# A change to a kernel

A Trainium2 kernel in raw Bass for eight cores. Each change is traced through the code before it is run; then its result is given, and at the end why.

## The inputs

From the reference program:

~~~python
D_MODEL = 1024
BATCH = 16
SEQ = 2048
DEPTH = 2
EPS = 1e-6
POOL_WINDOWS = (2, 4, 8, 16)
POOL_GROUPS = 4
POOL_DH = D_MODEL // 8
POOL_WIDTH = POOL_GROUPS * POOL_DH
CONV_WIDTH = D_MODEL // 2
CONV_K = 3
AB_IN = POOL_WIDTH + 3 * CONV_WIDTH
AB_OUT = POOL_WIDTH + CONV_WIDTH
SGU_CHUNK = 128
SGU_GROUPS = 4
SGU_DH = D_MODEL // 8
SGU_WIDTH = SGU_GROUPS * SGU_DH
SB_HEADS = 8
SB_DH = 64
SB_WIDTH = SB_HEADS * SB_DH
SB_BLOCK = 128
CD_IN = 2 * SGU_WIDTH + 3 * SB_WIDTH
CD_OUT = SGU_WIDTH + SB_WIDTH
D_FF = 4 * D_MODEL
N_AB = (DEPTH + 1) // 2
N_CD = DEPTH // 2
kernel_name = 'hybrid_pool_conv_sgu_stickbreak_trunk'
def setup_inputs(seed: int = 0) -> dict:
    key = jax.random.key(seed)
    ks = jax.random.split(key, 20)
    nrm = jax.random.normal
    f32 = jnp.float32
    res_scale = 1.0 / math.sqrt(2 * DEPTH)
    return {
        'x': nrm(ks[0], (BATCH, SEQ, D_MODEL), f32),
        'mix_norm_g': 1.0 + 0.01 * nrm(ks[1], (DEPTH, D_MODEL), f32),
        'mlp_norm_g': 1.0 + 0.01 * nrm(ks[2], (DEPTH, D_MODEL), f32),
        'ab_w_in': nrm(ks[3], (N_AB, D_MODEL, AB_IN), f32) * D_MODEL ** -0.5,
        'pool_w': nrm(ks[4], (N_AB, POOL_GROUPS, POOL_DH, POOL_DH), f32) * POOL_DH ** -0.5,
        'pool_scale': 1.0 + 0.02 * nrm(ks[5], (N_AB, POOL_GROUPS, POOL_DH), f32),
        'conv_w': nrm(ks[6], (N_AB, CONV_K, CONV_WIDTH), f32) * CONV_K ** -0.5,
        'conv_b': 0.01 * nrm(ks[7], (N_AB, CONV_WIDTH), f32),
        'ab_w_out': nrm(ks[8], (N_AB, AB_OUT, D_MODEL), f32) * AB_OUT ** -0.5 * res_scale,
        'cd_w_in': nrm(ks[9], (N_CD, D_MODEL, CD_IN), f32) * D_MODEL ** -0.5,
        'sgu_norm_g': 1.0 + 0.01 * nrm(ks[10], (N_CD, SGU_WIDTH), f32),
        'sgu_norm_b': 0.01 * nrm(ks[11], (N_CD, SGU_WIDTH), f32),
        'sgu_w': nrm(ks[12], (N_CD, SGU_GROUPS, SGU_CHUNK, SGU_CHUNK), f32) * SGU_CHUNK ** -0.5,
        'sgu_b': 1.0 + 0.01 * nrm(ks[13], (N_CD, SGU_GROUPS, SGU_CHUNK), f32),
        'cd_w_out': nrm(ks[14], (N_CD, CD_OUT, D_MODEL), f32) * CD_OUT ** -0.5 * res_scale,
        'mlp_w1': nrm(ks[15], (DEPTH, D_MODEL, D_FF), f32) * D_MODEL ** -0.5,
        'mlp_w2': nrm(ks[16], (DEPTH, D_FF, D_MODEL), f32) * D_FF ** -0.5 * res_scale,
        'final_norm_g': 1.0 + 0.01 * nrm(ks[17], (D_MODEL,), f32),
    }
~~~

## The kernel

This version passes the check below. Parts that the changes do not touch are left out, as marked.

~~~python
import contextlib
import numpy as np
import concourse.bass as bass
import concourse.mybir as mybir
from concourse.bass_utils import run_bass_kernel_spmd
F32 = mybir.dt.float32
BF16 = mybir.dt.bfloat16
AF = mybir.ActivationFunctionType
ALU = mybir.AluOpType
NCORES = 8
SEQ = 2048
D = 1024
NSEQ = 2
EPS = 1e-6
NEG = -30000.0
# ... lines 16 to 25 stand in the diff
VB = 0.0
GB = 0.0
SB = 0.0
TB = 0.0
WB = 10.0
HB = 0.0
# ... lines 32 to 35 left out
BANKS = {"g": (0, 1, 2, 3), "z": (4, 5), "pv": (6,), "n": (7,), "pool": (4, 5), "u": (0, 1, 2, 3), "d": (0, 1, 2, 3)}
# ... lines 37 to 63 left out
class T:
    __slots__ = ("w", "rs")
    def __init__(self):
        self.w = None
        self.rs = []
class Op:
    __slots__ = ("eng", "fn", "deps", "dma", "dur", "lat", "nbytes", "idx", "late", "start", "end",
                 "sig", "chan", "val", "val2", "vc", "waits", "succ", "npend", "ready", "aset", "boost", "tight")
# ... lines 72 to 81 left out
class Sched:
# ... lines 83 to 93 left out
    def op(self, eng, fn, rd=(), wr=(), dur=0.1, dma=None, nbytes=0, lat=0.0, aset=None, boost=0.0):
        o = Op()
        o.boost = boost
        o.tight = False
        o.eng = eng
        o.fn = fn
        o.dma = dma
        o.dur = dur
        o.lat = lat
        o.nbytes = nbytes
        o.aset = aset
        o.idx = len(self.ops)
        o.sig = dma is not None
        deps = {}
        for t in rd:
            if t.w is not None:
                deps[t.w] = 1
        for t in wr:
            if t.w is not None:
                deps[t.w] = 1
            for r in t.rs:
                deps[r] = 1
        o.deps = list(deps)
        for t in rd:
            t.rs.append(o)
        for t in wr:
            t.w = o
            t.rs = []
        self.ops.append(o)
        return o
# ... lines 124 to 173 left out
        aset = None
# ... lines 175 to 220 left out
    def place_waits(self):
# ... lines 222 to 225 left out
        for o in self.seq:
# ... lines 227 to 249 left out
            o.waits = list(best.values())
# ... lines 251 to 261 left out
    def prepare(self, nc, st, finals):
# ... lines 263 to 268 left out
        def run(name, eng):
            for o in self.by[name]:
# ... lines 271 to 274 left out
                if o.dma is not None:
                    ins.then_inc(dsem[o.dma], 16)
                elif o.sig:
                    ins.then_inc(esem[name], 1)
# ... lines 279 to 287 left out
        self.rs = []
class GOp:
    __slots__ = ("eng", "fn", "waits", "dma", "chan", "val", "sig", "vc", "idx", "val2")
class GSched:
# ... lines 292 to 304 left out
    def op(self, eng, fn, reads=(), writes=(), dma_key=None):
# ... lines 306 to 308 left out
        o.dma = dma_key is not None
        o.sig = o.dma
# ... lines 311 to 335 left out
        o.waits = list(best.values())
# ... lines 337 to 344 left out
        vc = dict(cur)
        vc[o.chan] = o.val
        o.vc = vc
# ... lines 348 to 354 left out
    def prepare(self, st, final_waits=()):
# ... lines 356 to 371 left out
        def run(engname, eng):
            for o in self.ops[engname]:
# ... lines 374 to 377 left out
                if o.sig:
                    if o.dma:
                        ins.then_inc(dsem[o.chan[1]], 16)
                    else:
                        ins.then_inc(esem[engname], 1)
# ... lines 383 to 394 left out
def _prep_weights(inp):
    blocks = []
# ... lines 397 to 438 left out
    cf = np.concatenate([
        gv, rc.reshape(128, 64),
        np.tile(inp["sgu_norm_g"][0].reshape(1, 512), (128, 1)),
        np.tile(inp["sgu_norm_b"][0].reshape(1, 512), (128, 1)),
        np.tile(inp["sgu_b"][0].reshape(1, 512), (128, 1)),
        np.full((128, 512), -0.5, np.float32),
    ], axis=1).astype(np.float32)
    j = np.arange(128)[:, None]
    k = np.arange(128)[None, :]
    ones = np.ones((128, 128), np.float32)
# ... lines 449 to 453 left out
    cb = np.concatenate([ones, ident, nui, nones, negm, poolw], axis=1).astype(np.float32)
# ... lines 455 to 458 left out
def _prep_new(inp):
    def col(v, n):
        return v.reshape(n, 128).T
    cf = np.zeros((128, 144), np.float32)
# ... lines 463 to 465 left out
    cf[:, 40:44] = inp["pool_scale"][0].T
    cf[:, 44:56] = inp["conv_w"][0].reshape(3, 4, 128).transpose(2, 0, 1).reshape(128, 12)
    cf[:, 56:60] = col(inp["conv_b"][0], 4)
    cf[:, 60] = EPS
    cf[:, 61:65] = col(inp["sgu_norm_g"][0], 4)
    cf[:, 65:69] = col(inp["sgu_norm_b"][0], 4)
    cf[:, 69] = -0.5
# ... lines 473 to 484 stand in the diff
        self.nseq = NSEQ
        self.nc = nc
        self.S = GSched(nc)
        self.xT, self.wblk, self.wmov, self.cf_d, self.cb_d, self.sg_d, self.oT = dram
        self.ps = ps
# ... lines 490 to 496 left out
    def sb(self, name, shape, dt, off=None):
# ... lines 498 to 500 left out
        nbytes = n * (4 if dt == F32 else 2)
        nbytes = (nbytes + 31) // 32 * 32
# ... lines 503 to 511 left out
        self.hT, _ = self.sb("hT", [128, 8, SEQ], F32)
        self.xn, _ = self.sb("xn", [128, 8, SEQ], BF16)
        self.mix, _ = self.sb("mix", [128, 8, SEQ], BF16)
        self.wring, _ = self.sb("wring", [128, GRING, 1024], BF16)
        self.cf, _ = self.sb("cfs", [128, 2176], F32)
        self.cb, _ = self.sb("cbs", [128, 1152], BF16)
        self.wmt, _ = self.sb("wmt", [128, 512], BF16)
        self.ms, _ = self.sb("ms", [128, 2, 512], F32)
# ... lines 520 to 534 left out
        self.pb, o = self.sb("pb", [128, SEQ], BF16, off=o)
# ... lines 536 to 538 left out
        self.rt = []
# ... lines 540 to 555 left out
        self.st6, o = self.sb("st6", [128, 4, 8], F32, off=o)
# ... lines 557 to 613 left out
        keep = self.scr_groups[self.scr_cur] if self.scr_cur is not None else []
        self.S.alias([t for t in cur if t not in keep], old)
        self.scr_cur = grp
    def bank(self):
        i = self.bank_rr
        self.bank_rr = (self.bank_rr + 1) % 8
        return i
# ... lines 621 to 660 left out
        S = self.S
# ... lines 662 to 676 left out
        S = self.S
        hT, ms, cf = self.hT, self.ms, self.cf
        sq = self.mix[:, 0:2, :].rearrange("p a (b n) -> p (a b) n", n=512)
        L_sq = [self.L_mix[c][t] for c in range(2) for t in range(4)]
        ones = self.cb[:, 0:128]
# ... lines 682 to 723 left out
    def mlp(self, l):
        S = self.S
        self.rmsnorm(8 + 16 * l)
        self.use_scratch("rt")
        rr = [0]
        for q in range(4):
            for j in range(8):
                def evac(t, bi, j=j):
                    ts = slice(t * 512, (t + 1) * 512)
                    r = rr[0] % 3
                    rr[0] += 1
                    S.op("act", lambda e: e.activation(out=self.rt[r][:], in_=self.bank_ap(bi), func=AF.Relu),
                         reads=[self.L_bank[bi]], writes=[self.L_rt[r]])
                    S.op("act", lambda e: e.activation(out=self.mix[:, j, ts], in_=self.rt[r][:], func=AF.Square),
                         reads=[self.L_rt[r]], writes=[self.L_mix[j][t]])
                self.proj_fm(self.xn, self.L_xn, evac)
            for c in range(8):
                def evac2(t, bi, c=c):
                    ts = slice(t * 512, (t + 1) * 512)
                    S.op("dve", lambda e: e.tensor_tensor(out=self.hT[:, c, ts], in0=self.bank_ap(bi),
                                                          in1=self.hT[:, c, ts], op=ALU.add),
                         reads=[self.L_bank[bi], self.L_h[c][t]], writes=[self.L_h[c][t]])
                self.proj_fm(self.mix, self.L_mix, evac2)
    def layer0(self):
        S = self.S
        cf = self.cf
# ... lines 750 to 752 left out
        T = SEQ
# ... lines 754 to 835 left out
        S = self.S
        cf = self.cf
# ... lines 838 to 911 left out
        ZB = [0, 1]
# ... lines 913 to 975 left out
    def att_item(self, a, ln, h, Tq, b, zi, avb):
        S = self.S
# ... lines 978 to 983 left out
        c0 = max(0, b - 4 * Tq) * 128
        q0 = Tq * 512 + c0
        q1 = (Tq + 1) * 512
        zb = 2 * zi + h
# ... lines 988 to 997 left out
        def zmm(pe, with_t):
# ... lines 999 to 1005 left out
            ins = None
            for i, (l, r) in enumerate(seq):
                ins = pe.matmul(out, lhsT=l, rhs=r, start=(i == 0), stop=(i == n - 1), skip_group_check=True)
            if diag:
                ins = pe.matmul(zp[:, c0:c0 + 128], lhsT=ident, rhs=negm, start=False, stop=True,
# ... lines 1011 to 1050 left out
        return self.S.prepare(st, final_waits=self.out_ops)
class Builder:
    def __init__(self, wseq=None):
        nc = self.nc = bass.Bass("TRN2", target_bir_lowering=False)
        self.S = Sched()
        self.xT = nc.dram_tensor("xT", [NSEQ, D, SEQ], F32, kind="ExternalInput").ap()
        self.wblk = nc.dram_tensor("wblk", [NBLK, 128, 1024], F32, kind="ExternalInput").ap()
        self.wmov = nc.dram_tensor("wmov", [2, 128, 4096], F32, kind="ExternalInput").ap()
        self.cf_d = nc.dram_tensor("cf", [128, 2176], F32, kind="ExternalInput").ap()
        self.cb_d = nc.dram_tensor("cb", [128, 1152], F32, kind="ExternalInput").ap()
# ... lines 1061 to 1070 stand in the diff
        self.oT = nc.dram_tensor("oT", [NSEQ, D, SEQ], F32, kind="ExternalOutput").ap()
        self.ps = [nc.alloc_psum_tensor("ps%d" % i, [128, 1024], F32) for i in range(4)]
        self.off = 16512
        self.lim = 229344
        self.recording = wseq is None
        self.wseq = [] if wseq is None else wseq
# ... lines 1077 to 1087 left out
    def sb(self, name, shape, dt, at=None):
# ... lines 1089 to 1091 left out
        nbytes = (n * (2 if dt == BF16 else 4) + 31) // 32 * 32
        if at is None:
            at = self.off
            self.off += nbytes
            assert self.off <= self.lim, (name, self.off)
        return self.nc.alloc_sbuf_tensor_at(name, list(shape), dt, offset=at), at, at + nbytes
    def alloc(self):
        nc = self.nc
        new = self.sb
        self.h = [new("h%d" % s, [128, 2, 8, 512], F32)[0] for s in range(2)]
        xn = [new("xn%d" % s, [128, 2, 8, 512], BF16) for s in range(2)]
        self.xn = [x[0] for x in xn]
        hid = [new("hid%d" % i, [128, 2, 8, 512], BF16) for i in range(2)]
        self.hid = [x[0] for x in hid]
        mx = [new("mix%d" % i, [128, 2, 8, 512], BF16) for i in range(2)]
# ... lines 1107 to 1127 stand in the diff
        self.K, _, at = new("K", [128, 4, 1024], BF16, at=at)
        self.V, _, at = new("V", [128, 8, 512], BF16, at=at)
        at = hid[0][1]
        self.XB, _, at = new("XB", [128, 1024], F32, at=at)
        self.PR, _, at = new("PR", [128, 1026], F32, at=at)
        self.Y, _, at = new("Y", [128, 1024], F32, at=at)
        self.PA, _, at = new("PA", [128, 1040], F32, at=at)
        self.X1, _, at = new("X1", [128, 1040], F32, at=at)
        self.X2, _, at = new("X2", [128, 1040], F32, at=at)
        self.pb, _, at = new("pb", [128, 1024], BF16, at=at)
        assert at <= hid[1][2]
        self.vnb = new("vnb", [128, 8, 512], BF16, at=hid[1][1])[0]
        self.sgst = new("sgst", [128, 1024], F32, at=tt_at)[0]
# ... lines 1141 to 1153 stand in the diff
        self.t_h = [[[T() for c in range(8)] for t in range(2)] for s in range(2)]
        self.t_xn = [[[T() for c in range(8)] for t in range(2)] for s in range(2)]
        self.t_hid = [[[T() for c in range(8)] for t in range(2)] for i in range(2)]
        self.t_mx = [[[T() for c in range(8)] for t in range(2)] for i in range(2)]
        self.t_ring = [T() for i in range(RING)]
        self.t_TT = [[T(), T()] for i in range(3)]
        self.t_Kh = T()
        self.t_Vh = T()
        self.t_cf, self.t_R, self.t_cb, self.t_wmt, self.t_fl, self.t_sg, self.t_ones, self.t_fm = T(), T(), T(), T(), T(), T(), T(), T()
        self.t_ms = [T(), T()]
        self.t_prh = [[T() for c in range(4)] for s in range(2)]
        self.t_pah = [[T() for c in range(4)] for s in range(2)]
        self.t_AT = [T() for i in range(NAT)]
        self.t_st6 = [T() for i in range(8)]
        self.t_K = [[T() for t in range(2)] for a in range(4)]
        self.t_V = [T() for n in range(8)]
        self.t_XB = [T(), T()]
        self.t_PR, self.t_Y, self.t_PA, self.t_X1, self.t_X2, self.t_pb = T(), T(), [T(), T(), T()], T(), T(), T()
        self.t_vnb = [T() for n in range(8)]
# ... lines 1173 to 1178 stand in the diff
    def mx_all(self, i):
        return [x for t in self.t_mx[i] for x in t]
    def xn_all(self, s):
        return [x for t in self.t_xn[s] for x in t]
    def conv_all(self):
        return self.t_XB + [self.t_PR, self.t_Y] + self.t_PA + [self.t_X1, self.t_X2, self.t_pb]
# ... lines 1185 to 1191 stand in the diff
        self.rr[kind] = i + 1
        return l[i % len(l)]
    def bap(self, i):
        return self.ps[i // 2][:, (i % 2) * 512:(i % 2) * 512 + 512]
    def size(self, key):
        return 2 if key[0] < 2 else (4 if key[2] == 0 else 3)
    def runs(self, pos, n):
        i = pos % RING
        if i + n <= RING:
            return [(i, 0, n)]
        return [(i, 0, RING - i), (0, RING - i, n)]
    def load(self, key, pos, n):
        kind, b, j = key
        S = self.S
        cast = False
        rd = []
        if kind == 2:
            src = self.wcm[b // 2][:, j * 2048:j * 2048 + n * 512]
            rd = self.t_wcm[b][j]
        elif key in self.t_wsc:
            src = self.wsc[b if kind == 0 else NBLK + 4 * b + j]
            rd = [self.t_wsc[key]]
        else:
            cast = True
            src = self.wblk[b] if kind == 0 else self.wmov[b][:, j * 1024:(j + 1) * 1024]
# ... lines 1217 to 1220 left out
        for i, a, e in self.runs(pos, n):
            w = e - a
            out = self.ring[:, i:i + w, :].rearrange("p a b -> p (a b)")
            S.op("pool", (lambda out, sr: (lambda eng: eng.dma_start(out=out, in_=sr)))(out, src[:, a * 512:e * 512]),
                 rd=rd, wr=[self.t_ring[x] for x in range(i, i + w)], dur=0.55, dma=("ring", i),
                 nbytes=w * (115000 if cast else 75000))
# ... lines 1227 to 1231 left out
    def store_ring(self, dst, i, w, t):
        src = self.ring[:, i:i + w, :].rearrange("p a b -> p (a b)")
# ... lines 1234 to 1264 left out
    def rs(self, p):
        return self.ring[:, p % RING, :]
    def rt(self, p):
        return self.t_ring[p % RING]
    def wk(self, pos, k):
        return self.ring[:, pos[k // 4] % RING, (k % 4) * 128:(k % 4) * 128 + 128]
    def mms(self, out, pairs, rd, wr, dur, skip=False):
        def fn(pe):
            ins = None
            n = len(pairs)
            for i, (l, r) in enumerate(pairs):
                ins = pe.matmul(out, lhsT=l, rhs=r, start=(i == 0), stop=(i == n - 1),
                                **({"skip_group_check": True} if skip else {}))
            return ins
        return self.S.op("pe", fn, rd=rd, wr=wr, dur=dur)
    def acc(self, out, l, r, start, stop, rd, wr, dur=0.22):
        return self.S.op("pe", lambda e: e.matmul(out, lhsT=l, rhs=r, start=start, stop=stop), rd=rd, wr=wr, dur=dur)
    def act(self, out, in_, func, rd, wr, n, aset=None, **kw):
        return self.S.op("act", lambda e: e.activation(out=out, in_=in_, func=func, **kw), rd=rd, wr=wr,
                         dur=0.17 + n * 0.00083, aset=aset)
    def tt(self, eng, out, a, b, op, rd, wr, dur):
        return self.S.op(eng, lambda e: e.tensor_tensor(out=out, in0=a, in1=b, op=op), rd=rd, wr=wr, dur=dur)
    def stt(self, out, a, sc, b, op0, op1, rd, wr, dur=0.8, eng="dve"):
        return self.S.op(eng, lambda e: e.scalar_tensor_tensor(out=out, in0=a, scalar=sc, in1=b, op0=op0, op1=op1),
                         rd=rd, wr=wr, dur=dur)
    def ts(self, eng, out, a, s1, s2, op0, op1, rd, wr, dur):
        kw = {} if op1 is None else {"op1": op1}
        return self.S.op(eng, lambda e: e.tensor_scalar(out=out, in0=a, scalar1=s1, scalar2=s2, op0=op0, **kw),
                         rd=rd, wr=wr, dur=dur)
    def cp(self, eng, out, a, rd, wr, dur):
        return self.S.op(eng, lambda e: e.tensor_copy(out=out, in_=a), rd=rd, wr=wr, dur=dur)
    def proj(self, key, src, t_src, evac, tiles=(0, 1), fine=False, hold=False, kind="g"):
# ... lines 1297 to 1313 left out
        S = self.S
# ... lines 1315 to 1358 left out
        TT, tT = self.TT, self.t_TT
# ... lines 1360 to 1420 left out
        m, tm = self.mx[0], self.t_mx[0]
        self.tsum(self.xn[s], self.t_xn[s], [m[:, 0, 0:4, :], m[:, 0, 4:8, :], m[:, 1, 0:4, :]],
                  [tm[0][0:4], [tm[0][4:6], tm[0][6:8]], [tm[1][0:2], tm[1][2:4]]])
    def up_strassen(self, s, base, q):
        X, tX = self.xn[s], self.t_xn[s]
        m, tm = self.mx[0], self.t_mx[0]
        hd, td = self.hid[q % 2], self.t_hid[q % 2]
        def group(g):
# ... lines 1429 to 1431 left out
            def prod(kind, hs, rhs, trhs, start, stop=True):
# ... lines 1433 to 1437 left out
                def fn(pe):
                    ins = None
                    for i, (l, r) in enumerate(pairs):
                        ins = pe.matmul(out, lhsT=l, rhs=r, start=start and i == 0, stop=(i == 3), skip_group_check=True)
# ... lines 1442 to 1493 left out
    def pairs(self, s, base, X, tX, eng, kind):
# ... lines 1495 to 1498 left out
        for c in range(0, 8, 2):
            steps += self.pair_std(base + c, s, c, X, tX, eng, kind)
        return [], steps
    def setup(self):
        S = self.S
        S.op("dve", lambda e: e.memset(self.ones[:], 1.0), wr=[self.t_ones], dur=0.1)
        S.op("sp", lambda e: e.dma_start(out=self.cf[:], in_=self.ncf_d), wr=[self.t_cf], dur=0.4, dma="cf", nbytes=73728,
             boost=1000.0)
        self.load_x(0, 0, (0,))
        self.load_x(0, 0, (1,), [self.t_h[0][0][5]])
        self.prefetch()
        S.op("pool", lambda e: e.dma_start(out=self.cb[:, 128:640], in_=self.ncb_d[:, 128:640]), rd=[self.t_h[0][1][5]],
# ... lines 1511 to 1519 stand in the diff
             dur=0.4, dma="bsb", nbytes=262144)
        self.tt("dve", self.wmt[:], self.sgst[:, 0:512], self.sgst[:, 512:1024], ALU.mult, [self.t_sg], [self.t_wmt], 0.7)
        S.alias([x for y in self.t_TT for x in y], [self.t_sg])
        bi = self.bank("n")
        self.mms(self.bap(bi), [(self.ones[:], self.wmt[:])], [self.t_ones, self.t_wmt], [self.t_bank[bi]], 0.3)
        ba = self.bap(bi)
        for g in range(4):
# ... lines 1527 to 1537 stand in the diff
        steps = []
        def squares(q):
            def f():
                r = range(q * 4, q * 4 + 4)
                self.act(xn[:, t, q * 4:q * 4 + 4, :], h[:, t, q * 4:q * 4 + 4, :], AF.Square,
                         [th[c] for c in r], [tx[c] for c in r], 2048)
            return f
        st = {}
        def sums():
            self.tt("dve", xn[:, t, 0:4, :], xn[:, t, 0:4, :], xn[:, t, 4:8, :], ALU.add, tx, tx[0:4], 1.22)
            self.tt("dve", xn[:, t, 0:2, :], xn[:, t, 0:2, :], xn[:, t, 2:4, :], ALU.add, tx[0:4], tx[0:2], 0.69)
            self.tt("dve", xn[:, t, 0, :], xn[:, t, 0, :], xn[:, t, 1, :], ALU.add, tx[0:2], tx[0:1], 0.43)
# ... lines 1550 to 1561 left out
        def rstd1():
# ... lines 1563 to 1571 left out
            self.act(self.ms[m][:], self.bap(bi), AF.Ln, [self.t_bank[bi], self.t_cf], [self.t_ms[m]], 512, aset="ln",
                     scale=1.0 / D, bias=self.cf[:, 60:61])
# ... lines 1574 to 1598 left out
        def square(c):
            def f():
                self.act(xn[:, t, c, :], h[:, t, c, :], AF.Square, [th[c]], [tx[c]], 512)
                if final is not None:
                    self.act(h[:, t, c, :], h[:, t, c, :], AF.Copy, [th[c], self.t_cf], [th[c]], 512,
                             scale=self.cf[:, gcol + c:gcol + c + 1])
# ... lines 1605 to 1610 left out
    def layer0_in(self, s, p, m, tiles=(0, 1), first=True, last=True):
        S = self.S
        mx, tm = self.mx[m], self.t_mx[m]
        xn, tx = self.xn[s], self.t_xn[s]
        cf = self.cf
        XB, PR, Y, PA, X1, X2, pb = self.XB, self.PR, self.Y, self.PA, self.X1, self.X2, self.pb
# ... lines 1617 to 1620 left out
        more = p == 0 or tiles[-1] == 0
# ... lines 1622 to 1737 left out
    def mlp(self, s, l, quarters=4, alone=False, mk=None):
# ... lines 1739 to 1767 left out
        def ups(q):
            b0 = base + q * 16
# ... lines 1770 to 1778 left out
        segs = [ups(0) + ups(1)]
        if alone and base in self.t_wcm:
# ... lines 1781 to 1806 left out
    def layer1_in(self, s, p):
        S = self.S
        mx, tm = self.mx[0], self.t_mx[0]
        xn, tx = self.xn[s], self.t_xn[s]
        cf = self.cf
        def mov(which, evac):
            slots = []
            def chunk(n):
                def f():
# ... lines 1816 to 1821 stand in the diff
                    pairs = [(xn[:, t, k, c0:c0 + 128], self.rs(slots[k])) for k in range(8)]
                    self.mms(self.bap(bi), pairs, [self.rt(x) for x in slots] + tx[t], [self.t_bank[bi]], MM8)
                    evac(n, bi)
                    if n == 7:
                        self.release(slots)
                return f
            return [chunk(n) for n in range(8)]
        def ev_v(n, bi):
            self.cp("dve", self.V[:, n, :], self.bap(bi), [self.t_bank[bi]], [self.t_V[n]], 0.69)
        def qk(a):
            def ev_q(t, bi):
                self.act(mx[:, t, 4 + a, :], self.bap(bi), AF.Copy, [self.t_bank[bi]], [tm[t][4 + a]], 512)
# ... lines 1834 to 1855 left out
        def gate(t, g):
            def f():
# ... lines 1858 to 1860 left out
                def fn(pe):
                    ins = None
                    for n in range(4):
                        ins = pe.matmul(ba[:, n * 128:(n + 1) * 128], lhsT=self.vnb[:, t * 4 + n, g * 128:(g + 1) * 128],
# ... lines 1865 to 1879 left out
        for a in range(4):
            steps += qk(a)
        steps += sv + [u(g) for g in range(4)]
        def last():
            for f in gates:
# ... lines 1885 to 1894 stand in the diff
        def begin():
# ... lines 1896 to 1905 stand in the diff
            def f():
                n0 = len(S.ops)
                unit1(a, t, qb)
                for o in S.ops[n0:]:
                    if o.eng == "act":
                        o.boost = SB
                    if o.eng == "dve":
                        o.boost = TB
            def unit1(a, t, qb):
                i = t * 4 + qb
                gi = p * 8 + i
# ... lines 1917 to 1934 stand in the diff
                    ins = None
                    for lo, hi, src in segs:
                        for hh in range(2):
                            hp = slice(hh * 64, hh * 64 + 64)
                            ins = pe.matmul(self.bap(zb[hh])[:, lo:hi], lhsT=mx[hp, t, 4 + a, qb * 128:(qb + 1) * 128],
# ... lines 1940 to 1973 stand in the diff
                vb = [(jj, b) for jj, b in enumerate(blocks) if b >= 0]
                def fv(pe):
                    ins = None
# ... lines 1977 to 1991 stand in the diff
            for t in range(2):
                for qb in range(4):
                    steps.append(unit(a, t, qb))
# ... lines 1995 to 2004 stand in the diff
    def weave(self, main, side, upto=1.0, after=0.0):
        total = sum(self.wgt.get(f, 1.0) for f in main)
        m = len(side)
        done = 0
        acc = 0.0
        for f in main:
            f()
            acc += self.wgt.get(f, 1.0)
            x = (acc / total - after) / (upto - after)
            want = min(m, max(0, int(m * x + 1e-9)))
            while done < want:
                side[done]()
                done += 1
        for g in side[done:]:
            g()
    def program(self):
        self.setup()
        for p in range(2):
            if p == 0:
                for f in self.norm_tile(0, 0, 0, fine=True) + self.norm_tile(0, 1, 0):
                    f()
                m0, l0 = self.layer0_in(0, 0, 0)
                self.weave(m0[:2], [])
                self.weave(m0[2:], [lambda: self.load_x(1, 0, (0, 1), [self.t_xn[0][1][7]])] + self.norm(1, 0))
            else:
                m0, l0 = self.layer0_in(0, 1, 0)
                self.weave(m0, self.norm_tile(1, 1, 32, final=0) + [lambda: self.load_x(1, 1, (1,))]
                           + self.norm_tile(1, 0, 0) + self.norm_tile(1, 1, 0))
            l0()
            m1, l1 = self.layer0_in(1, p, 1)
            self.weave(m1[:8] + self.out_proj(0, 0, 0), [])
            self.weave(m1[8:], self.norm(0, 8))
# ... lines 2037 to 2048 stand in the diff
            e1()
            m = self.mlp(0, 1)
            self.weave(sum(m[:4], []), self.attention(1, p), upto=0.75)
            self.weave(self.out_proj(1, 1, 0), [])
            self.weave(sum(m[4:], []), self.norm(1, 24), upto=0.5)
            if p == 0:
# ... lines 2055 to 2061 stand in the diff
                self.weave(d1, self.norm_tile(1, 0, 32, final=0) + [lambda: self.load_x(1, 1, (0,))])
            else:
                self.weave(d1, self.norm_tile(1, 0, 32, final=1))
        for f in self.norm_tile(1, 1, 32, final=1, fine=True):
            f()
        self.flag()
# ... lines 2068 to 2077 stand in the diff
        self.flag_op.sig = True
    def build(self):
        nc = self.nc
        S = self.S
        S.order()
        S.place_waits()
        with contextlib.ExitStack() as st:
            run, wait_for = S.prepare(nc, st, self.finals)
            gbar = st.enter_context(nc.semaphore("gbar"))
            dram = (self.xT, self.wblk, self.wmov, self.cf_d, self.cb_d, self.sg_d, self.oT)
            general = GeneralBuilder(nc, dram, self.ps).build(st)
# ... lines 2089 to 2135 left out
~~~

## The check

Each version is built for the chip and then run in the instruction-level simulator with its race detector on. The run must end, and the outputs must be finite and agree with the reference within bounds. A version can fail by a data race, a semaphore race, a deadlock, NaN or inf, wrong values, a read of memory that it has not written, or a refusal by the build. The simulator fills memory that was never written with NaN and refuses most reads of bytes that still belong to an earlier tile.

## Change 1, to the kernel above

~~~diff
--- before.py
+++ after.py
@@ -16,10 +16,13 @@
 ENGS = ("pe", "act", "dve", "pool", "sp")
 NBLK = 172
 GRING = 5
-RING = 12
+RING = 16
 NAT = 5
 OUTS = False
 MM8 = 1.735
+CTAIL = 2.0 ** -70
+OFLOOR = 2.0 ** -76
+VCEIL = 3.9
 RB = 20.0
 NB = 10.0
 ZB = 20.0
@@ -473,12 +476,12 @@
     for g, wdw in enumerate((2, 4, 8, 16)):
         cf[:, 80 + g * 16:96 + g * 16] = 1.0 / np.minimum(np.arange(16) + 1, wdw)
     bsb = np.ascontiguousarray(np.broadcast_to(inp["sgu_b"][0].reshape(1, 512), (128, 512))).astype(np.float32)
-    floor = np.zeros((128, 2, 384), np.float32)
+    floor = np.zeros((128, 2, 256), np.float32)
     q = np.arange(128)[:, None]
     k = np.arange(128)[None, :]
-    floor[:, :, 256:] = (k >= q).astype(np.float32)[:, None, :]
+    floor[:, :, 128:] = (k >= q).astype(np.float32)[:, None, :]
     cb = np.concatenate([np.ones((128, 128), np.float32), inp["pool_w"][0].transpose(1, 0, 2).reshape(128, 512),
-                         floor.reshape(128, 768)], axis=1).astype(np.float32)
+                         floor.reshape(128, 512)], axis=1).astype(np.float32)
     return dict(ncf=cf, bsb=bsb, ncb=cb)
 class GeneralBuilder:
     def __init__(self, nc, dram, ps):
@@ -1061,10 +1064,10 @@
         self.sg_d = nc.dram_tensor("sg", [128, 1024], F32, kind="ExternalInput").ap()
         self.ncf_d = nc.dram_tensor("ncf", [128, 144], F32, kind="ExternalInput").ap()
         self.bsb_d = nc.dram_tensor("bsb", [128, 512], F32, kind="ExternalInput").ap()
-        self.ncb_d = nc.dram_tensor("ncb", [128, 1408], F32, kind="ExternalInput").ap()
+        self.ncb_d = nc.dram_tensor("ncb", [128, 1152], F32, kind="ExternalInput").ap()
         self.wsc = nc.dram_tensor("wsc", [NBLK + 8, 128, 1024], BF16, kind="Internal").ap()
         self.wcm = nc.dram_tensor("wcm", [NBLK // 2, 128, 3584], BF16, kind="Internal").ap()
-        self.kvd = nc.dram_tensor("kvd", [2, 128, 2048], BF16, kind="Internal").ap()
+        self.kvd = nc.dram_tensor("kvd", [2, 128, 1024], BF16, kind="Internal").ap()
         self.t_wsc = {}
         self.t_wcm = {}
         self.t_kvd = [[T(), T()], [T(), T()]]
@@ -1107,21 +1110,24 @@
         self.mx = [x[0] for x in mx]
         self.ring = new("ring", [128, RING, 512], BF16)[0]
         self.TT, tt_at, _ = new("TT", [128, 3, 4, 512], BF16)
-        self.Kh = new("Kh", [128, 4, 256], BF16)[0]
-        self.Vh = new("Vh", [128, 2, 512], BF16)[0]
+        self.Kh = new("Kh", [128, 4, 128], BF16)[0]
+        self.Vh = new("Vh", [128, 512], BF16)[0]
         self.cf = new("cfs", [128, 144], F32)[0]
         self.R = new("R", [128, 4, 128], F32)[0]
-        self.cb = new("cbs", [128, 1408], BF16)[0]
+        self.cb = new("cbs", [128, 1152], BF16)[0]
         self.wmt = new("wmt", [128, 512], BF16)[0]
         self.ones = new("ones", [128, 128], BF16)[0]
         self.ms = [new("ms%d" % i, [128, 512], F32)[0] for i in range(2)]
-        self.flags = new("flags", [128, 208], F32)[0]
+        self.flags = new("flags", [128, 224], F32)[0]
         self.fl2 = new("fl2", [128, 8], F32)[0]
         self.fl3 = new("fl3", [128, 2], BF16)[0]
         self.fl4 = new("fl4", [128, 2], mybir.dt.int32)[0]
         self.prh = [new("prh%d" % s, [128, 4, 2], F32)[0] for s in range(2)]
         self.pah = [new("pah%d" % s, [128, 4, 16], F32)[0] for s in range(2)]
-        self.AT = [new("AT%d" % i, [128, 6, 128], BF16)[0] for i in range(NAT)]
+        self.AT = [new("AT%d" % i, [128, 4, 128], BF16)[0] for i in range(NAT)]
+        self.om = new("om", [128, 512], BF16)[0]
+        self.t_om = T()
+        self.t_vs = T()
         self.st6 = new("st6", [128, 8, 8], F32)[0]
         self.cT = [new("cT%d" % i, [128, 512], F32, at=mx[0][1] + 12288 + i * 2048)[0] for i in range(2)]
         at = mx[1][1]
@@ -1141,13 +1147,15 @@
         self.keep = [[None, None], [None, None]]
         self.C = [[None, None], [None, None]]
         self.A = [[None, None], [None, None]]
+        self.sq = [[None, None], [None, None]]
         self.stg = [[], []]
         for s in range(2):
             at = xn[s][1]
             for j in range(2):
-                self.keep[s][j], _, at = new("keep%d%d" % (s, j), [128, 768], F32, at=at)
-                self.C[s][j], _, at = new("C%d%d" % (s, j), [128, 768], F32, at=at)
-                self.A[s][j], _, at = new("A%d%d" % (s, j), [128, 768], BF16, at=at)
+                self.keep[s][j], _, at = new("keep%d%d" % (s, j), [128, 512], F32, at=at)
+                self.C[s][j], _, at = new("C%d%d" % (s, j), [128, 512], F32, at=at)
+                self.A[s][j], _, at = new("A%d%d" % (s, j), [128, 512], BF16, at=at)
+                self.sq[s][j], _, at = new("sq%d%d" % (s, j), [128, 512], BF16, at=at)
             assert at <= xn[s][2]
             for j in range(8):
                 self.stg[s].append(new("stg%d%d" % (s, j), [128, 512], F32, at=xn[s][1] + j * 2048)[0])
@@ -1173,6 +1181,7 @@
         self.t_keep = [T(), T()]
         self.t_C = [T(), T()]
         self.t_A = [T(), T()]
+        self.t_sq = [T(), T()]
         self.t_bank = [T() for i in range(8)]
     def hid_all(self, i):
         return [x for t in self.t_hid[i] for x in t]
@@ -1185,7 +1194,7 @@
     def kv_all(self):
         return [x for a in self.t_K for x in a] + self.t_V
     def att_all(self):
-        return self.t_keep + self.t_C + self.t_A
+        return self.t_keep + self.t_C + self.t_A + self.t_sq
     def bank(self, kind):
         l = BANKS[kind]
         i = self.rr.get(kind, 0)
@@ -1511,9 +1520,10 @@
              wr=[self.t_cb], dur=0.55, dma="cb", nbytes=120000)
         for i in range(NAT):
             S.op("pool", (lambda i: (lambda e: e.memset(self.AT[i][:], 0.0)))(i), wr=[self.t_AT[i]], dur=0.75)
+        S.op("dve", lambda e: e.memset(self.om[:], 1.0), wr=[self.t_om], dur=0.2)
     def setup2(self):
         S = self.S
-        S.op("pool", lambda e: e.dma_start(out=self.cb[:, 640:1408], in_=self.ncb_d[:, 640:1408]), rd=[self.t_mx[0][0][0]], wr=[self.t_fm], dur=0.55,
+        S.op("pool", lambda e: e.dma_start(out=self.cb[:, 640:1152], in_=self.ncb_d[:, 640:1152]), rd=[self.t_mx[0][0][0]], wr=[self.t_fm], dur=0.55,
              dma="fm", nbytes=170000)
         S.op("sp", lambda e: e.dma_start(out=self.sgst[:], in_=self.sg_d), rd=[self.t_mx[0][0][0]], wr=[self.t_sg], dur=0.4, dma="sg", nbytes=524288)
         S.op("sp", lambda e: e.dma_start(out=self.R[:].rearrange("p g t -> p (g t)"), in_=self.bsb_d), rd=[self.t_mx[0][0][0]], wr=[self.t_R],
@@ -1527,11 +1537,13 @@
             self.stt(self.R[:, g, :], ba[:, g * 128:(g + 1) * 128], self.cf[:, 65 + g:66 + g], self.R[:, g, :],
                      ALU.mult, ALU.add, [self.t_bank[bi], self.t_cf, self.t_R], [self.t_R], 0.35)
     def load_x(self, s, p, tiles=(0, 1), after=()):
+        w = 1 if s == 0 else 2
         for t in tiles:
-            for c in range(8):
-                src = self.xT[s, c * 128:(c + 1) * 128, p * 1024 + t * 512:p * 1024 + (t + 1) * 512]
-                self.S.op("sp", (lambda t, c, src: (lambda e: e.dma_start(out=self.h[s][:, t, c, :], in_=src)))(t, c, src),
-                          rd=list(after), wr=[self.t_h[s][t][c]], dur=0.45, dma=("h", s, t, c), nbytes=262144)
+            for c in range(0, 8, w):
+                src = self.xT[s, c * 128:(c + w) * 128, p * 1024 + t * 512:p * 1024 + (t + 1) * 512].rearrange(
+                    "(a p) n -> p a n", a=w)
+                self.S.op("sp", (lambda t, c, src: (lambda e: e.dma_start(out=self.h[s][:, t, c:c + w, :], in_=src)))(t, c, src),
+                          rd=list(after), wr=self.t_h[s][t][c:c + w], dur=0.45, dma=("h", s, t, c), nbytes=262144 * w)
     def norm_tile(self, s, t, gcol, final=None, fine=False):
         S = self.S
         h, xn, th, tx = self.h[s], self.xn[s], self.t_h[s][t], self.t_xn[s][t]
@@ -1816,6 +1828,8 @@
                     if n == 0:
                         for j in range(4):
                             slots.extend(self.take((1, which, j)))
+                        if which == 1 and s == 0 and p == 0:
+                            self.vbound(slots)
                     t = n // 4
                     c0 = (n % 4) * 128
                     bi = self.bank("g")
@@ -1885,10 +1899,27 @@
                 f()
             S.alias(self.hid_all(1), self.t_vnb)
         return steps, last
+    def vbound(self, slots):
+        S = self.S
+        TT = self.TT[:].rearrange("p a b n -> p (a b) n")
+        for k in range(8):
+            self.act(TT[:, k, :], self.rs(slots[k]), AF.Square, [self.rt(slots[k])], [self.t_TT[k // 4][k % 4 // 2]], 512)
+        bi = self.bank("n")
+        self.mms(self.bap(bi), [(self.ones[:], TT[:, k, :]) for k in range(8)],
+                 self.t_TT[0] + self.t_TT[1] + [self.t_ones], [self.t_bank[bi]], MM8)
+        f = self.fl2
+        S.op("dve", lambda e: e.tensor_reduce(out=f[:, 2:3], in_=self.bap(bi), axis=mybir.AxisListType.X, op=ALU.max),
+             rd=[self.t_bank[bi]], wr=[self.t_vs], dur=0.7)
+        g = self.cf[:, 16:24]
+        g2 = self.st6[:, 0, :]
+        self.tt("dve", g2, g, g, ALU.mult, [self.t_cf], [self.t_st6[0]], 0.1)
+        S.op("dve", lambda e: e.tensor_reduce(out=f[:, 3:4], in_=g2, axis=mybir.AxisListType.X, op=ALU.max),
+             rd=[self.t_st6[0]], wr=[self.t_vs], dur=0.1)
+        self.tt("dve", f[:, 2:3], f[:, 2:3], f[:, 3:4], ALU.mult, [self.t_vs], [self.t_vs], 0.1)
     def attention(self, s, p):
         S = self.S
         mx, tm = self.mx[0], self.t_mx[0]
-        floor = self.cb[:, 640:1408]
+        floor = self.cb[:, 640:1152]
         steps = []
         cnt = [0]
         pv = {}
@@ -1896,10 +1927,10 @@
             S.alias(self.att_all(), self.xn_all(s))
             if p == 1:
                 kd = self.kvd[s]
-                S.op("sp", lambda e: e.dma_start(out=self.Kh[:], in_=kd[:, 0:1024].rearrange("p (a n) -> p a n", a=4)),
-                     rd=[self.t_kvd[s][0]], wr=[self.t_Kh], dur=0.4, dma=("kvl", 0), nbytes=262144)
-                S.op("sp", lambda e: e.dma_start(out=self.Vh[:].rearrange("p a n -> p (a n)"), in_=kd[:, 1024:2048]),
-                     rd=[self.t_kvd[s][1]], wr=[self.t_Vh], dur=0.4, dma=("kvl", 1), nbytes=262144)
+                S.op("sp", lambda e: e.dma_start(out=self.Kh[:], in_=kd[:, 0:512].rearrange("p (a n) -> p a n", a=4)),
+                     rd=[self.t_kvd[s][0]], wr=[self.t_Kh], dur=0.4, dma=("kvl", 0), nbytes=131072)
+                S.op("sp", lambda e: e.dma_start(out=self.Vh[:], in_=kd[:, 512:1024]),
+                     rd=[self.t_kvd[s][1]], wr=[self.t_Vh], dur=0.4, dma=("kvl", 1), nbytes=131072)
             for j in range(2):
                 S.op("pool", (lambda j: (lambda e: e.memset(self.A[s][j][:], 0.0)))(j), wr=[self.t_A[j]], dur=0.75)
         def unit(a, t, qb):
@@ -1917,18 +1948,17 @@
                 u = cnt[0]
                 cnt[0] += 1
                 j = u % 2
-                c0 = max(0, 2 - gi) * 128
+                c0 = max(0, 1 - gi) * 128
                 keep, C, A = self.keep[s][j], self.C[s][j], self.A[s][j]
                 tk, tC, tA = self.t_keep[j], self.t_C[j], self.t_A[j]
-                blocks = [gi - 2 + jj for jj in range(3)]
+                blocks = [gi - 1, gi]
                 segs = []
                 nh = sum(1 for b in blocks if 0 <= b < p * 8)
                 if nh:
-                    b0 = max(0, gi - 2) - (p * 8 - 2)
-                    segs.append((c0, c0 + nh * 128, lambda hp: self.Kh[hp, a, b0 * 128:(b0 + nh) * 128]))
-                m0 = max(p * 8, gi - 2) - p * 8
+                    segs.append((0, 128, lambda hp: self.Kh[hp, a, :]))
+                m0 = max(p * 8, gi - 1) - p * 8
                 m1 = i + 1
-                segs.append((384 - (m1 - m0) * 128, 384, lambda hp: self.K[hp, a, m0 * 128:m1 * 128]))
+                segs.append((256 - (m1 - m0) * 128, 256, lambda hp: self.K[hp, a, m0 * 128:m1 * 128]))
                 zb = BANKS["z"]
                 zt = [self.t_bank[x] for x in zb]
                 def fz(pe):
@@ -1940,34 +1970,34 @@
                                             rhs=src(hp), start=True, stop=True, skip_group_check=True)
                     return ins
                 rk = [self.t_K[a][x // 4] for x in range(m0, m1)] + ([self.t_Kh] if nh else [])
-                S.op("pe", fz, rd=rk + [tm[t][4 + a]], wr=zt, dur=0.35, boost=ZB)
+                S.op("pe", fz, rd=rk + [tm[t][4 + a]], wr=zt, dur=0.25, boost=ZB)
                 z2 = self.ps[zb[0] // 2][:].rearrange("p (b n) -> p b n", b=2)
                 k2 = keep[:].rearrange("p (b n) -> p b n", b=2)
-                self.act(k2[:, :, c0:384], z2[:, :, c0:384], AF.Sigmoid, zt, [tk], 2 * (384 - c0), aset="sig", scale=-0.125)
+                self.act(k2[:, :, c0:256], z2[:, :, c0:256], AF.Sigmoid, zt, [tk], 2 * (256 - c0), aset="sig", scale=-0.125)
                 if c0 == 0:
                     S.op("dve", lambda e: e.tensor_tensor_scan(out=C[:, ::-1], data0=keep[:, ::-1], data1=floor[:, ::-1],
                                                                initial=1.0, op0=ALU.mult, op1=ALU.max),
-                         rd=[tk, self.t_fm], wr=[tC], dur=1.75)
+                         rd=[tk, self.t_fm], wr=[tC], dur=1.25)
                 else:
                     for hh in range(2):
-                        lo, hi = hh * 384 + c0, hh * 384 + 384
+                        lo, hi = hh * 256 + c0, hh * 256 + 256
                         S.op("dve", (lambda lo, hi: (lambda e: e.tensor_tensor_scan(
                             out=C[:, lo:hi][:, ::-1], data0=keep[:, lo:hi][:, ::-1], data1=floor[:, lo:hi][:, ::-1],
                             initial=1.0, op0=ALU.mult, op1=ALU.max)))(lo, hi),
                              rd=[tk, self.t_fm], wr=[tC], dur=0.2 + 0.0021 * (hi - lo))
                 C2 = C[:].rearrange("p (b n) -> p b n", b=2)
                 A2 = A[:].rearrange("p (b n) -> p b n", b=2)
-                if gi > 2:
+                if gi > 1:
                     self.nfl = self.rr.get("fl", 0)
                     self.rr["fl"] = self.nfl + 2
                     fo = self.flags[:, self.nfl:self.nfl + 2].rearrange("p (b n) -> p b n", b=2)
                     self.cp("pool", fo, C2[:, :, 0:1], [tC], [self.t_fl], 0.5)
-                self.tt("dve", A2[:, :, c0:383], C2[:, :, c0 + 1:384], C2[:, :, c0:383], ALU.subtract, [tC], [tA],
-                        0.15 + 0.00105 * 2 * (383 - c0))
+                self.tt("dve", A2[:, :, c0:255], C2[:, :, c0 + 1:256], C2[:, :, c0:255], ALU.subtract, [tC], [tA],
+                        0.15 + 0.00105 * 2 * (255 - c0))
                 ai = self.rr.get("AT", 0) % NAT
                 self.rr["AT"] = ai + 1
                 S.op("sp", lambda e: e.dma_start_transpose(out=self.AT[ai][:], in_=A[:]), rd=[tA], wr=[self.t_AT[ai]],
-                     dur=1.4, dma=("AT", ai), nbytes=300000, lat=1.2)
+                     dur=1.2, dma=("AT", ai), nbytes=220000, lat=1.2)
                 if qb == 0:
                     pv["b"] = self.bank("pv")
                 pb = pv["b"]
@@ -1977,15 +2007,21 @@
                     for n, (jj, b) in enumerate(vb):
                         for hh in range(2):
                             vc = slice(a * 128 + hh * 64, a * 128 + hh * 64 + 64)
-                            lt = self.V[:, b - p * 8, vc] if b >= p * 8 else self.Vh[:, b - p * 8 + 2, vc]
+                            lt = self.V[:, b - p * 8, vc] if b >= p * 8 else self.Vh[:, vc]
                             ins = pe.matmul(self.bap(pb)[hh * 64:hh * 64 + 64, qb * 128:(qb + 1) * 128], lhsT=lt,
-                                            rhs=self.AT[ai][:, hh * 3 + jj, :], start=(n == 0), stop=(n == len(vb) - 1),
+                                            rhs=self.AT[ai][:, hh * 2 + jj, :], start=(n == 0), stop=(n == len(vb) - 1),
                                             skip_group_check=True)
                     return ins
                 rv = [self.t_V[b - p * 8] for jj, b in vb if b >= p * 8] + ([self.t_Vh] if nh else [])
-                S.op("pe", fv, rd=rv + [self.t_AT[ai]], wr=[self.t_bank[pb]], dur=0.4, boost=VB)
+                S.op("pe", fv, rd=rv + [self.t_AT[ai]], wr=[self.t_bank[pb]], dur=0.27, boost=VB)
                 if qb == 3:
                     self.cp("dve", mx[:, t, 4 + a, :], self.bap(pb), [self.t_bank[pb]], [tm[t][4 + a]], 0.69)
+                    q0 = 256 if gi < 8 and t == 0 else 0
+                    k = a % 2
+                    sq = self.sq[s][k]
+                    self.act(sq[:, q0:512], mx[:, t, 4 + a, q0:512], AF.Square, [tm[t][4 + a]], [self.t_sq[k]], 512)
+                    self.tt("dve", self.om[:, q0:512], self.om[:, q0:512], sq[:, q0:512], ALU.min, [self.t_sq[k], self.t_om],
+                            [self.t_om], 0.43)
             return f
         steps.append(begin)
         for a in range(4):
@@ -1995,10 +2031,10 @@
         def end():
             if p == 0:
                 kd = self.kvd[s]
-                S.op("sp", lambda e: e.dma_start(out=kd[:, 0:1024].rearrange("p (a n) -> p a n", a=4), in_=self.K[:, :, 768:1024]),
-                     rd=[x[1] for x in self.t_K], wr=[self.t_kvd[s][0]], dur=0.4, dma=("kvs", 0), nbytes=262144)
-                S.op("sp", lambda e: e.dma_start(out=kd[:, 1024:2048], in_=self.V[:, 6:8, :].rearrange("p a n -> p (a n)")),
-                     rd=self.t_V[6:8], wr=[self.t_kvd[s][1]], dur=0.4, dma=("kvs", 1), nbytes=262144)
+                S.op("sp", lambda e: e.dma_start(out=kd[:, 0:512].rearrange("p (a n) -> p a n", a=4), in_=self.K[:, :, 896:1024]),
+                     rd=[x[1] for x in self.t_K], wr=[self.t_kvd[s][0]], dur=0.4, dma=("kvs", 0), nbytes=131072)
+                S.op("sp", lambda e: e.dma_start(out=kd[:, 512:1024], in_=self.V[:, 7, :]),
+                     rd=self.t_V[7:8], wr=[self.t_kvd[s][1]], dur=0.4, dma=("kvs", 1), nbytes=131072)
             S.alias(self.xn_all(s), self.att_all())
         steps.append(end)
         return steps
@@ -2037,12 +2073,12 @@
             l1()
             if p == 0:
                 self.setup2()
-            self.weave(sum(self.mlp(0, 0, alone=True), []), [])
+            self.weave(sum(self.mlp(0, 0), []), [])
             self.weave(self.out_proj(1, 0, 1), self.norm(0, 16))
             i0, e0 = self.layer1_in(0, p)
             self.weave(i0, self.norm(1, 8), upto=0.7)
             e0()
-            self.weave(sum(self.mlp(1, 0, mk=None if p else "pool"), []), self.attention(0, p), upto=0.75)
+            self.weave(sum(self.mlp(1, 0), []), self.attention(0, p), upto=0.75)
             self.weave(self.out_proj(0, 1, 0), self.norm(1, 16))
             i1, e1 = self.layer1_in(1, p)
             self.weave(i1, self.norm(0, 24), upto=0.7)
@@ -2055,7 +2091,7 @@
                 side = self.norm(0, 32, final=0) + [lambda: self.load_x(0, 1)] + self.norm(0, 0)
             else:
                 side = self.norm(0, 32, final=1)
-            self.weave(sum(self.mlp(1, 1, 3, alone=True, mk=None if p else "dve"), []), side)
+            self.weave(sum(self.mlp(1, 1, 3), []), side)
             d0, d1 = self.down_tiles(1, 1, 3)
             self.weave(d0, [])
             if p == 0:
@@ -2068,10 +2104,17 @@
     def flag(self):
         S = self.S
         n = self.rr["fl"]
-        t2, t3, t4 = T(), T(), T()
-        S.op("dve", lambda e: e.tensor_reduce(out=self.fl2[:, 0:1], in_=self.flags[:, 0:n], axis=mybir.AxisListType.X, op=ALU.max),
+        f = self.fl2
+        t1, t2, t3, t4 = T(), T(), T(), T()
+        S.op("dve", lambda e: e.tensor_reduce(out=f[:, 0:1], in_=self.flags[:, 0:n], axis=mybir.AxisListType.X, op=ALU.max),
              rd=[self.t_fl], wr=[t2], dur=0.4)
-        self.ts("dve", self.fl3[:, 0:1], self.fl2[:, 0:1], 0.0, None, ALU.is_gt, None, [t2], [t3], 0.1)
+        S.op("dve", lambda e: e.tensor_reduce(out=f[:, 1:2], in_=self.om[:], axis=mybir.AxisListType.X, op=ALU.min),
+             rd=[self.t_om], wr=[t1], dur=0.7)
+        self.ts("dve", f[:, 4:5], f[:, 0:1], CTAIL, None, ALU.is_gt, None, [t2], [t2], 0.1)
+        self.ts("dve", f[:, 5:6], f[:, 1:2], OFLOOR, None, ALU.is_lt, None, [t1], [t1], 0.1)
+        self.ts("dve", f[:, 6:7], f[:, 2:3], VCEIL, None, ALU.is_gt, None, [self.t_vs], [self.t_vs], 0.1)
+        self.tt("dve", f[:, 4:5], f[:, 4:5], f[:, 5:6], ALU.max, [t1, t2], [t2], 0.1)
+        self.tt("dve", self.fl3[:, 0:1], f[:, 4:5], f[:, 6:7], ALU.max, [t2, self.t_vs], [t3], 0.1)
         bi = self.bank("n")
         self.mms(self.bap(bi)[:, 0:1], [(self.ones[:], self.fl3[:, 0:1])], [t3, self.t_ones], [self.t_bank[bi]], 0.1)
         self.flag_op = self.cp("dve", self.fl4[:, 0:1], self.bap(bi)[:, 0:1], [self.t_bank[bi]], [t4], 0.1)
~~~

### Trace

1. Hunks in order.
- Constants: `RING` 12→16; new `CTAIL`, `OFLOOR`, `VCEIL`.
- `floor` [128,2,384]→[128,2,256]; `ncb`/`cb` 1408→1152 columns; `kvd` 2048→1024.
- `alloc`: `Kh` [128,4,128], `Vh` [128,512], `flags` 224, `AT` [128,4,128], new `om`, `t_om`, `t_vs`.
- `keep`, `C`, `A` 768→512; new `sq`, `t_sq`, added to `att_all`.
- `setup`: memset of `om`; `setup2`: `cb[:, 640:1152]`.
- `load_x`: two chunks per DMA for s=1.
- `mov` calls new `vbound` (`TT`, bank "n", `fl2[:, 2:4]`, `st6[:, 0, :]`).
- `attention`: window 3→2 blocks, `gi > 1`, Square into `sq`, min into `om`, smaller kv store/load.
- `program`: `alone` and `mk` dropped.
- `flag`: three conditions.

2. SBUF per partition, sequential allocations. `ring` +4×1024 = +4096; `Kh` −1024; `Vh` −1024; `cb` −512; `flags` 832→896, +64; `AT` 5×(1536→1024) = −2560; `om` +1024. Net +64 bytes. Does that break `self.off <= self.lim`? From 16512: h 65536, xn 32768, hid 32768, mx 32768, ring 16384, TT 12288 give 209024. Then Kh 1024, Vh 1024, cf 576, R 2048, cb 2304, wmt 1024, ones 256, ms 4096, flags 896, fl2–fl4 96, prh 64, pah 512, AT 5120, om 1024, st6 256 sum to 20320. Total 229344, equal to `lim = 229344`; the assert is `<=` and holds. The lines of `alloc` are all printed, 1107–1127 and 1141–1153 in the diff. Lines 1077–1087 and 1089–1091 are left out. The overlay in `xn`: per j 2048+2048+1024+1024 = 6144, twice 12288 ≤ 16384.

3. Semaphores. Whether each DMA key gets its own `dsem` is in omitted lines. Ring keys grow by 4; h keys for s=1 fall from 16 to 8 (c = 0,2,4,6). The net count falls.

4. `load_x`, s=1, c=6: source rows 768:1024 as `(a p) n -> p a n`, shape [128,2,512]; destination `h[1][:, t, 6:8, :]`; `wr=self.t_h[s][t][6:8]` names both trackers. The partition step stays in dim 0 on the SBUF side. `w` is a local of each call, so the lambda captures the right value.

5. Window indices.
- p=0, gi=0: c0=128, blocks [−1,0], nh=0, m0=0, m1=1, segment 128:256 from `K[..,0:128]`. `A[0:128]` holds the memset zero; vb = [(1,0)].
- gi=1: c0=0, segment 0:256 from K 0:256.
- p=1, gi=8: nh=1, `Kh` into 0:128, m0=0, segment 128:256. `Kh` is `K[:, :, 896:1024]`, block 7; `Vh` is `V[:, 7, :]`; both come through `kvd` under `t_kvd`.
- gi=15: m0=6, m1=8, K 768:1024.
The two `start=True` segments share a bank but each is a single matmul, so clearing bits loses nothing. Column 255 of each half of `A` is never written by the subtract and keeps the zero from `begin`. The transpose of `A` [128,512] into [128,4,128] gives blocks hh·2+jj, the index `fv` uses. The scan resets at columns 511 and 255 because `floor` is 1 there (k=127 ≥ q).

6. Flag count. Per sequence, 4 values of a × (6+8) units × 2 columns = 112; two sequences 224, the new width. The old formula, 4×13×2×2 = 208, matches the old constant.

7. `sq`/`om`. At qb=3, gi is 3, 7, 11, 15; q0=256 only for gi=3. The Square reads `mx[:, t, 4+a, q0:512]` after the copy through `tm[t][4+a]`; the min reads exactly `sq[:, q0:512]` through `t_sq[k]`. `om` is memset in `setup` under `t_om`. Is `sq` ordered against `xn` users? `t_sq` joins `att_all`, which `begin` and `end` alias to `xn_all(s)`. The trackers are shared between s=0 and s=1, and the alias pair brackets each attention call, so the hand-over is covered. Both min inputs start at partition 0.

8. `vbound`, TT. Slots: four `take` calls of size 2 give 8, as `pairs` uses `slots[k]` for k<8. Row k of the view is `TT[k//4, k%4]`, tracker `t_TT[k//4][k%4//2]`. The other TT users are left out. `sgst` overlays TT bytes 0:4096; `setup2` runs `S.alias(t_TT.., [self.t_sg])` earlier in program order than `layer1_in(0, 0)`, so the squares follow the `wmt` read. Ring reads are registered before `release` at n==7. If TT held live sums across this point they would be clobbered; the steps that would show it are left out, and `mlp(0, 0)` has ended by then.

9. `vbound`, bank 7 and small tiles. In the norm woven beside it, `sums` and `rstd1` are separate steps. `weave` emits one main step and then whole side steps, so a main step can land between two side steps. Does `vbound` overwrite the sums there? The matmul of the norm lies in omitted lines 1550–1571, inside `sums` or `rstd1`; the printed `bi` beside the `Ln` in `rstd1` does not settle it. This stays open as a possible wrong-value fault for one tile of sequence 1. `st6[:, 0, :]` is written under `t_st6[0]` before chunk 0's evac and read back before it in program order. `f[:, 2:3]` and `f[:, 3:4]` are written under `t_vs`, then multiplied; write-after-write and read-after-write edges come from `op`. The reduce reads one PSUM operand on VectorE, which is legal.

10. `flag`. Writers before readers: column 0 (t2), 1 (t1), 4 from 0 (t2), 5 from 1 (t1), 6 from 2 (`t_vs`), 4 from 4,5, then `fl3` from 4,6. Each read names its writer's tracker. Column 7 is never read.

11. Values. With logits z near unit variance, each keep factor is about 0.5, mean log roughly −0.8. C at column 0 covers at least 128 keys: about e^−103 with spread near 7, against `CTAIL` 2^−70 ≈ e^−48.5. Truncated attention mass is negligible. V-column squared norms are about 1±0.05, times g² near 1.07, below 3.9. `om` below 2^−76 needs an output under 2^−38 in magnitude, or exactly 0; position 0 (zero output) is skipped by q0=256. A raised flag appears to select the `GeneralBuilder` path; that branch is left out.

12. Dropping `alone` and `mk`. The printed `if alone and base in self.t_wcm` branch is no longer entered; loads read `wcm` only through `t_wcm[b][j]`. Which keys get requested without `mk` is decided in omitted lines. `runs` wraps on `RING` generically, and four more slots relax ring pressure.

13. Weighing. No printed line shows a certain fault. Space fits exactly, indices and flag counts agree, and every new read has a tracked writer. The riskiest new access is `vbound`'s write to TT, closed by `S.alias([x for y in self.t_TT for x in y], [self.t_sg])` and the `t_TT` edges; the bank 7 interleave of step 9 is possible only and unproven. The forecast is a pass.

Verdict before the run: it passes the check (chance of passing: 66 in 100).

### Result

The version passed the check. It also gave the right result on a Trainium2 chip.

## Why change 1 passed

A near version failed with a data race:

~~~text
PsumBankConflict: PSUM bank conflict (core 0): PE WRITE(ps2) and the earlier PE WRITE(ps2) both use PSUM bank 4, partitions 0-31, and nothing orders them: the earlier instruction is PE instruction #2095 and engine PE is only synchronized with PE instructions through #2074. PSUM collision: two Tensor Engine matmuls from different row tiles (stationary operands at SBUF partitions 0 and 64, tiling mode 64x128) write the same PSUM bank quadrant (partitions 0-127 and 0-127) without ordering. The PE array runs different row tiles of one tiling mode concurrently; on trn2 this is NRT error 1004 (PSUM_COLLISION) at 4 or more fp32 columns per matmul and silently wrong sums at 1-2 columns.
[cut]
~~~

From that version to this one:

~~~diff
--- before.py
+++ after.py
@@ -1960,6 +1960,6 @@
                 m1 = i + 1
                 segs.append((256 - (m1 - m0) * 128, 256, lambda hp: self.K[hp, a, m0 * 128:m1 * 128]))
-                zb = self.bank("z")
-                zt = [self.t_bank[zb]]
+                zb = BANKS["z"]
+                zt = [self.t_bank[x] for x in zb]
                 def fz(pe):
                     ins = None
@@ -1967,10 +1967,10 @@
                         for hh in range(2):
                             hp = slice(hh * 64, hh * 64 + 64)
-                            ins = pe.matmul(self.bap(zb)[:, hh * 256 + lo:hh * 256 + hi], lhsT=mx[hp, t, 4 + a, qb * 128:(qb + 1) * 128],
+                            ins = pe.matmul(self.bap(zb[hh])[:, lo:hi], lhsT=mx[hp, t, 4 + a, qb * 128:(qb + 1) * 128],
                                             rhs=src(hp), start=True, stop=True, skip_group_check=True)
                     return ins
                 rk = [self.t_K[a][x // 4] for x in range(m0, m1)] + ([self.t_Kh] if nh else [])
                 S.op("pe", fz, rd=rk + [tm[t][4 + a]], wr=zt, dur=0.25, boost=ZB)
-                z2 = self.bap(zb).rearrange("p (b n) -> p b n", b=2)
+                z2 = self.ps[zb[0] // 2][:].rearrange("p (b n) -> p b n", b=2)
                 k2 = keep[:].rearrange("p (b n) -> p b n", b=2)
                 self.act(k2[:, :, c0:256], z2[:, :, c0:256], AF.Sigmoid, zt, [tk], 2 * (256 - c0), aset="sig", scale=-0.125)
~~~

The score matmuls in `fz` are the most exposed place. Each head half takes its stationary operand from `mx[hp, t, 4 + a, ...]` with `hp = slice(hh * 64, hh * 64 + 64)`, so hh=0 and hh=1 start at partitions 0 and 64: two row tiles. With the window cut to 256 columns, both halves fit in one 512-column bank.

The near version packed them so, with `zb = self.bank("z")` and `self.bap(zb)[:, hh * 256 + lo:hh * 256 + hi]`. The message reports two PE writes to bank 4 of `ps2` from stationary partitions 0 and 64. The repair changes only the banks that `fz` writes and the view that the Sigmoid reads, so these are writes of the two halves. Both sit inside one `S.op("pe", fz, ...)`, so `zt` puts no wait between them.

The rule comes from the message, and the Trainium skill's "PSUM — Partial Sum Buffer" agrees: different row tiles may not write one bank and quadrant at once, and software must keep them apart.

The passing version keeps `zb = BANKS["z"]` and `self.bap(zb[hh])[:, lo:hi]`: hh=0 writes bank 4, hh=1 bank 5. The two segments that share a bank at gi=8 belong to one row tile.

The fast path drops keys older than two blocks, but `flag` tests `CTAIL`, `OFLOOR` and `VCEIL` at run time and likely selects `GeneralBuilder`; that branch is not printed.

The trace in hindsight. One statement in step 5 is false, without harm: at p=0, gi=0, `A[0:128]` holds the memset zero only for a=0. For a=1 to 3 the unit reuses `A[s][0]`, whose columns 0:255 of each half the unit for gi=6 of the previous a has written. The stale block reaches `AT` but is not used, because `vb` is [(1,0)]. The recounts hold: +64 bytes, total 229344 equal to `lim`, 224 flag columns. Step 5 cleared `fz` for shared-bank `start=True` segments but never tested the row-tile rule across `hh`, the risk the near version hit; step 13 named the TT write as riskiest instead. Steps 3, 8, 9, 11 and 12 rested partly on left-out lines; step 11's sizes are estimates. The pass settles step 9's bank 7 doubt and step 12's dropped `alone` and `mk` for these inputs, provided the output came from the fast path; no message shows whether the flag was raised.

To carry over. When a narrower window lets two per-head matmul outputs fit in one PSUM bank, check where each stationary operand starts. Operands at partitions 0 and 64 in one tiling mode are different row tiles; where their outputs would share a bank quadrant, they need separate banks, or a wait or an explicit drain between them.
